# A change to a kernel

A Trainium2 kernel in Tile. Each change is traced through the code before it is run; then its result is given, and at the end why.

## The inputs

From the reference program:

~~~python
D_MODEL = 1024
BATCH = 1
SEQ = 1024
DEPTH = 2
HEAD_DIM = 64
N_A_LAYERS = DEPTH // 2
N_B_LAYERS = DEPTH - N_A_LAYERS
MAIN_W = (3 * D_MODEL) // 4
DIFF_HEADS = MAIN_W // (2 * HEAD_DIM)
DIFF_W = DIFF_HEADS * 2 * HEAD_DIM
SB_HEADS = MAIN_W // HEAD_DIM
SB_W = SB_HEADS * HEAD_DIM
MEM_HEADS = 4
MEM_LEN = 256
MEM_W = D_MODEL - MAIN_W
MEM_HEAD_DIM = MEM_W // MEM_HEADS
MIX_W = DIFF_W + MEM_W
A_IN = 3 * DIFF_W + MEM_W + MIX_W
B_IN = SB_W + MEM_W + MIX_W
ROPE_DIM = HEAD_DIM // 4
ROPE_THETA = 500000.0
BLOCK = 128
EPS = 1e-6
kernel_name = "yoco_diffattn_stickbreak_memory_hybrid"
_drawn_inputs = setup_inputs
def setup_inputs(seed: int = 0) -> dict:
    key = jax.random.key(seed)
    ks = jax.random.split(key, 24)
    nrm = lambda k, shape: jax.random.normal(k, shape, jnp.float32)
    gain = lambda k, shape: 1.0 + 0.02 * nrm(k, shape)
    s_in = D_MODEL ** -0.5
    return {
        "x": nrm(ks[0], (BATCH, SEQ, D_MODEL)),
        "mem": nrm(ks[1], (BATCH, MEM_LEN, D_MODEL)),
        "positions": jnp.broadcast_to(jnp.arange(SEQ, dtype=jnp.int32), (BATCH, SEQ)),
        "a_norm": gain(ks[2], (N_A_LAYERS, D_MODEL)),
        "a_w_in": nrm(ks[3], (N_A_LAYERS, D_MODEL, A_IN)) * s_in,
        "a_q_norm": gain(ks[4], (N_A_LAYERS, HEAD_DIM)),
        "a_k_norm": gain(ks[5], (N_A_LAYERS, HEAD_DIM)),
        "a_lambda_q1": 0.1 * nrm(ks[6], (N_A_LAYERS, HEAD_DIM)),
        "a_lambda_k1": 0.1 * nrm(ks[7], (N_A_LAYERS, HEAD_DIM)),
        "a_lambda_q2": 0.1 * nrm(ks[8], (N_A_LAYERS, HEAD_DIM)),
        "a_lambda_k2": 0.1 * nrm(ks[9], (N_A_LAYERS, HEAD_DIM)),
        "a_subln": gain(ks[10], (N_A_LAYERS, 2 * HEAD_DIM)),
        "a_w_out": nrm(ks[11], (N_A_LAYERS, MIX_W, D_MODEL)) * (MIX_W ** -0.5),
        "kv_norm": gain(ks[12], (D_MODEL,)),
        "w_kv_shared": nrm(ks[13], (D_MODEL, 2 * SB_W)) * s_in,
        "b_norm": gain(ks[14], (N_B_LAYERS, D_MODEL)),
        "b_w_in": nrm(ks[15], (N_B_LAYERS, D_MODEL, B_IN)) * s_in,
        "b_w_out": nrm(ks[16], (N_B_LAYERS, MIX_W, D_MODEL)) * (MIX_W ** -0.5),
        "mem_norm": gain(ks[17], (DEPTH, D_MODEL)),
        "mem_w_kv": nrm(ks[18], (DEPTH, D_MODEL, 2 * MEM_W)) * s_in,
        "mem_q_norm": gain(ks[19], (DEPTH, MEM_HEAD_DIM)),
        "mem_k_norm": gain(ks[20], (DEPTH, MEM_HEAD_DIM)),
    }
def setup_inputs(seed=0):
    import zlib
    import numpy as np
    out = dict(_drawn_inputs(seed))
    spreads = {}
    factors = {'a_norm': 3.328,
     'a_q_norm': 7.348,
     'a_k_norm': 6.316,
     'a_lambda_q1': 5.236,
     'a_lambda_k2': 8.0,
     'a_subln': 6.139,
     'kv_norm': 8.0,
     'b_norm': 8.0,
     'mem_norm': 8.0,
     'mem_q_norm': 8.0,
     'mem_k_norm': 8.0}
    for name, (base, spread) in spreads.items():
        noise = np.random.default_rng([zlib.crc32(name.encode()), seed]).standard_normal(out[name].shape)
        drawn = base * np.exp(spread * noise) if base else spread * noise
        out[name] = __import__('jax').numpy.asarray(drawn.astype(out[name].dtype))
    for name, factor in factors.items():
        out[name] = (out[name] * factor).astype(out[name].dtype)
    return out
~~~

## The kernel

This version passes the check below. Parts that the changes do not touch are left out, as marked.

~~~python
from contextlib import ExitStack
import concourse.bass as bass
import concourse.tile as tile
from concourse import mybir
from concourse._compat import with_exitstack
from concourse.masks import make_identity
F32 = mybir.dt.float32
F32R = mybir.dt.float32r
BF16 = mybir.dt.bfloat16
AF = mybir.ActivationFunctionType
ALU = mybir.AluOpType
AX = mybir.AxisListType
PSUM = bass.MemoryType.PSUM
# ... lines 14 to 20 left out
def _parts(value, bits, n):
    import math
    out = []
    for _ in range(n):
        m, e = math.frexp(value)
        q = math.ldexp(math.floor(m * 2 ** bits), e - bits)
        out.append(q)
# ... lines 28 to 32 left out
def trunk(ctx: ExitStack, tc: tile.TileContext, xT, memT, pos, gains, vecs, wA, wAm, wAg, wAo,
          wB, wBm, wBg, wBo, wM, invf, out):
    nc = tc.nc
    P = 128
    V, S, G, T = nc.vector, nc.scalar, nc.gpsimd, nc.tensor
    cst = ctx.enter_context(tc.tile_pool(name="cst", bufs=1))
    hp = ctx.enter_context(tc.tile_pool(name="hp", bufs=2))
    wp = ctx.enter_context(tc.tile_pool(name="wp", bufs=11))
    rawp = ctx.enter_context(tc.tile_pool(name="rawp", bufs=4))
    kp = ctx.enter_context(tc.tile_pool(name="kp", bufs=3))
    vp = ctx.enter_context(tc.tile_pool(name="vp", bufs=3))
    qp = ctx.enter_context(tc.tile_pool(name="qp", bufs=6))
    ep = ctx.enter_context(tc.tile_pool(name="ep", bufs=4))
    wtp = ctx.enter_context(tc.tile_pool(name="wtp", bufs=2))
    wk = ctx.enter_context(tc.tile_pool(name="wk", bufs=2))
    sm = ctx.enter_context(tc.tile_pool(name="sm", bufs=4))
    slp = ctx.enter_context(tc.tile_pool(name="slp", bufs=5))
    drp = ctx.enter_context(tc.tile_pool(name="drp", bufs=1, space=bass.MemoryType.DRAM))
    psc = ctx.enter_context(tc.tile_pool(name="psc", bufs=3, space=PSUM))
# ... lines 52 to 58 stand in the diff
    identR = cst.tile([P, P], F32R, name="identR")
    V.tensor_copy(identR, identF)
    maskA = cst.tile([P, 512], BF16, name="maskA")
    V.memset(maskA, 0.0)
    G.affine_select(out=maskA[:, 384:], in_=maskA[:, 384:], pattern=[[-1, P]], compare_op=ALU.is_ge, fill=NEG,
                    base=0, channel_multiplier=1)
    onesD = cst.tile([P, 1], F32, name="onesD")
    V.memset(onesD, 1.0 / 1024.0)
    onesV = cst.tile([P, 1], F32, name="onesV")
    V.memset(onesV, 1.0 / 128.0)
    mhalf = cst.tile([P, 8], F32, name="mhalf")
    V.memset(mhalf, -0.5)
    gn = cst.tile([P, 41], F32, name="gn")
    nc.scalar.dma_start(gn, gains)
# ... lines 73 to 77 left out
    def tt(eng, out_, a, b, op):
        eng.tensor_tensor(out_, a, b, op)
    def urgent(off=HP):
        return tc.high_priority(offset=off)
# ... lines 82 to 84 left out
    def load_w(src, n, gcols=(), way="pool"):
        raw = rawp.tile([P, 384], F32, name="raw", tag="raw")
        nc.sync.dma_start(raw[:, :n], src)
        w = wp.tile([P, 2, 384], F32R, name="w", tag="w")
        if way == "vector" and gcols:
            for a, b, g in gcols:
                S.activation(w[:, 0, a:b], raw[:, a:b], AF.Copy, scale=g)
                V.scalar_tensor_tensor(w[:, 1, a:b], raw[:, a:b], g, w[:, 0, a:b].bitcast(F32),
                                       ALU.mult, ALU.subtract)
            return w
        for a, b, g in gcols:
            G.tensor_scalar(raw[:, a:b], raw[:, a:b], g, 0.0, ALU.mult, ALU.add)
        if way == "pool":
            G.tensor_scalar(w[:, 0, :n], raw[:, :n], 1.0, 0.0, ALU.mult, ALU.add)
        else:
            S.copy(w[:, 0, :n], raw[:, :n])
        tt(V if way == "vector" else G, w[:, 1, :n], raw[:, :n], w[:, 0, :n].bitcast(F32), ALU.subtract)
        return w
    def load_packed(src, gbase=None, way="pool"):
        ws = []
        flat = src.rearrange("p k m -> p (k m)")
        for i, k0 in enumerate((0, 3, 6)):
# ... lines 107 to 110 left out
            ws.append(load_w(flat[:, k0 * P:(k0 + n) * P], n * P, gc, way))
        return lambda part, kt: ws[kt // 3][:, part, (kt % 3) * P:(kt % 3 + 1) * P]
# ... lines 113 to 115 left out
    def squares(a, x, first):
        if first:
            S.activation(a[:, 0, :], x, AF.Square)
        else:
            S.activation(a[:, 1, :], x, AF.Square)
            tt(V, a[:, 0, :], a[:, 0, :], a[:, 1, :], ALU.add)
    def load_x(src, c, gbase, l, hs, pool, m, st=None):
        st = {} if st is None else st
        def piece(i):
# ... lines 125 to 129 left out
            xs = pool.tile([P, m, 512], F32, name="xs", tag="wT" if pool is wtp else "e")
            nc.sync.dma_start(xs, src[:, m * i:m * i + m, :])
            for j in range(m):
# ... lines 133 to 135 left out
                if gbase is None:
                    S.copy(h[:, 0, kt, :], xs[:, j, :])
                    tt(V, h[:, 1, kt, :], xs[:, j, :], h[:, 0, kt, :].bitcast(F32), ALU.subtract)
                else:
                    g = gn[:, gbase + kt:gbase + kt + 1]
                    S.activation(h[:, 0, kt, :], xs[:, j, :], AF.Copy, scale=g)
                    V.scalar_tensor_tensor(h[:, 1, kt, :], xs[:, j, :], g, h[:, 0, kt, :].bitcast(F32),
                                           ALU.mult, ALU.subtract)
# ... lines 144 to 151 left out
        def rows():
# ... lines 153 to 156 left out
            S.copy(rb[:, c * 512:(c + 1) * 512], t)
# ... lines 158 to 166 left out
    def rope_tables():
# ... lines 168 to 172 left out
        tt(V, ang.rearrange("p (b f) -> p b f", f=8), pf[:, :8].unsqueeze(2).broadcast_to([P, 8, 8]),
# ... lines 174 to 177 left out
        V.tensor_scalar(m, m, MAGIC, None, ALU.subtract)
# ... lines 179 to 181 left out
        V.tensor_scalar(n, n, MAGIC, None, ALU.subtract)
# ... lines 183 to 190 left out
        S.activation(cs, ra, AF.Sin, scale=-1.0, bias=hpi)
# ... lines 192 to 196 left out
        for qk in range(2):
            gv = vb[:, qk, :]
            for half in range(2):
                sl = slice(half * 8, half * 8 + 8)
                so = slice(8 - half * 8, 16 - half * 8)
                tt(V, cg[:, :, qk, sl], cs3, gv[:, sl].unsqueeze(1).broadcast_to([P, 8, 8]), ALU.mult)
                tt(V, sg[:, :, qk, sl], nsn3 if half == 0 else sn3,
                   gv[:, so].unsqueeze(1).broadcast_to([P, 8, 8]), ALU.mult)
    nlam = cst.tile([P, 1], F32, name="nlam")
    def lambdas():
# ... lines 207 to 210 left out
        for i in range(2):
            tt(V, t[:, i, :], lv[:, 2 * i, :], lv[:, 2 * i + 1, :], ALU.mult)
        V.tensor_reduce(d, t, AX.X, ALU.add)
        S.activation(d, d, AF.Exp)
        tt(V, nlam, d[:, 1:2], d[:, 0:1], ALU.subtract)
        V.tensor_scalar(nlam, nlam, LAMBDA_INIT, None, ALU.subtract)
    def new_nat():
        return wk.tile([P, 10, 64], F32R, name="nat", tag="nat", bufs=3)
    def head_rs(ps, ng, er):
        sq = wk.tile([P, 256], F32, name="sq", tag="sq")
        S.activation(sq[:, :ng * 64], ps[:, :ng * 64], AF.Square, scale=0.125)
        ss = sm.tile([P, 4], F32, name="ss", tag="ss")
        V.tensor_reduce(ss[:, :ng], sq[:, :ng * 64].rearrange("p (g d) -> p g d", d=64), AX.X, ALU.add)
        V.tensor_scalar(ss[:, :ng], ss[:, :ng], er, None, ALU.add)
        rsqrt_pool(ss[:, :ng], ng)
        return ss
    def split_qk(A4, scale=None):
# ... lines 228 to 230 left out
        if scale is None:
            S.copy(nat[:, 0:4:3, :], A4[:, 0, :, :])
            S.copy(kh, kd)
        else:
            S.activation(nat[:, 0:4:3, :], A4[:, 0, :, :], AF.Copy, scale=scale)
            S.activation(kh, kd, AF.Copy, scale=scale)
        for i, (lo, hi) in enumerate(((1, 0), (8, 4))):
            o, a, h = nat[:, lo:lo + 2, :], A4[:, i, :, :], nat[:, hi:hi + 4:3, :].bitcast(F32)
            if scale is None:
                tt(G, o, a, h, ALU.subtract)
            else:
                V.scalar_tensor_tensor(o, a, scale, h, ALU.mult, ALU.subtract)
        return nat
    C512, C384, C256 = 648, 489, 327
    def mixed(main, fill):
        r = []
        tm, tf = sum(c for c, _ in main) or 1, sum(c for c, _ in fill) or 1
        i = j = 0
        dm = df = 0.0
        while i < len(main) or j < len(fill):
            if j >= len(fill) or (i < len(main) and dm / tm <= df / tf):
                r.append(main[i])
                i, dm = i + 1, dm + main[i][0]
            else:
                r.append(fill[j])
                j, df = j + 1, df + fill[j][0]
        return r
    def merge(main, fill):
        for _, f in mixed(main, fill):
            f()
    def mm3(o, a, b, first, last):
        T.matmul(o, a[0], b[0], start=first, stop=False)
        T.matmul(o, a[0], b[1], start=False, stop=False)
        T.matmul(o, a[1], b[0], start=False, stop=last)
    def P_chunks(u, b, hs):
        st = {}
        def go(kt):
            if kt == 0:
                st["ps"] = ppj.tile([P, 512], F32, name="pq", tag="pj")
            h, tok, w = hs[b // 4], slice((b % 4) * P, (b % 4 + 1) * P), u.ws[kt]
            mm3(st["ps"][:, :u.n], (h[:, 0, kt, tok], h[:, 1, kt, tok]), (w[:, 0, :u.n], w[:, 1, :u.n]),
                kt == 0, kt == 7)
            if kt == 7:
                u.evac(b, st["ps"])
        c = C384 if u.n == 384 else C256
        return [(c, lambda kt=kt: go(kt)) for kt in range(8)]
    def first_P(u, hs):
        st = []
        def go(kt):
            if kt == 0:
                st.extend(psc.tile([P, 512], F32, name="pq0", tag="sc") for _ in range(3))
                st.append(ptr.tile([P, 512], F32, name="pq0", tag="tr"))
            for b in range(4):
                h, tok, w = hs[0], slice(b * P, (b + 1) * P), u.ws[kt]
                mm3(st[b][:, :u.n], (h[:, 0, kt, tok], h[:, 1, kt, tok]), (w[:, 0, :u.n], w[:, 1, :u.n]),
                    kt == 0, kt == 7)
        def ev(b):
            u.evac(b, st[b])
        return [(4 * C384, lambda kt=kt: go(kt)) for kt in range(8)], [(0, lambda b=b: ev(b)) for b in range(4)]
    silu = {}
    def gate_chunks(l, t, wf, hs, c):
        st = {}
        def go(kt):
            if kt == 0:
                st["ps"] = ppj.tile([P, 512], F32, name="pg", tag="pj")
            f, h, ps = wf[t], hs[c], st["ps"]
            mm3(ps, (f(0, kt), f(1, kt)), (h[:, 0, kt, :], h[:, 1, kt, :]), kt == 0, kt == 7)
            if kt < 7:
                return
            tok = slice(c * 512, c * 512 + 512)
            sl = silu[(l, t, c)] = slp.tile([P, 512], F32, name="sl", tag="sl")
            if l == 0:
                tt(V, sl, ps, rb[:, tok], ALU.mult)
                S.activation(ps, sl, AF.Abs)
                S.activation(ps, ps, AF.Tanh, scale=0.5)
                for o in (0, 256):
                    e = wk.tile([P, 256], F32, name="ge", tag="tmp")
                    G.tensor_scalar(e, sl[:, o:o + 256], 0.0, None, ALU.min)
                    S.activation(e, e, AF.Exp)
                    V.scalar_tensor_tensor(e, ps[:, o:o + 256], 1.0, e, ALU.add, ALU.mult)
                    V.scalar_tensor_tensor(sl[:, o:o + 256], e, 0.5, sl[:, o:o + 256], ALU.mult, ALU.mult)
            else:
                tt(V, sl, ps, rb[:, tok], ALU.mult)
                S.activation(ps, sl, AF.Sigmoid)
                tt(V, sl, sl, ps, ALU.mult)
        return [(C512, lambda kt=kt: go(kt)) for kt in range(8)]
    def silu_cols(l, t, c):
        return silu[(l, t, c // 2)][:, c % 2 * 256:c % 2 * 256 + 256]
    def T_chunks(u, b):
        def keys():
# ... lines 321 to 325 left out
            with urgent():
                S.copy(u.k[b // 4][:, :, o:o + P], t[:, :384].rearrange("p (g t) -> p g t", g=3))
        def queries():
            nat = u.nat.pop(b)
# ... lines 330 to 333 left out
            with urgent():
                S.copy(q, t[:, :256].rearrange("p (g t) -> p g t", g=2))
# ... lines 336 to 340 left out
    def scores(u, c, b, i):
# ... lines 342 to 344 left out
        sc = psc.tile([P, 512], F32, name="sc", tag="sc")
        m = max(n, 256)
        T.matmul(sc[:, :m], q[:, c, :], k[:, c, :m], start=True, stop=False)
        T.matmul(sc[:, :m], q[rows, c, :], k[rows, 2, :m], start=False, stop=True)
        return sc[:, :n]
    def scores_cost(n):
        return 2 * 0.4245 * max(n, 256) + 30
    def to_wT(w, nk, wT, qo, k0=0):
# ... lines 353 to 356 left out
        hi = wT[:, 0, k0:k0 + nk, qo:qo + P]
        with urgent():
            S.copy(hi, t3)
            tt(V, wT[:, 1, k0:k0 + nk, qo:qo + P], t3, hi.bitcast(F32), ALU.subtract)
    def new_wT(n):
        return [wtp.tile([P, 2, 4, 256], F32R, name="wT", tag="wT") for _ in range(n)]
    def causal_wT(u, b, key):
        cc = b // 2
        ng = (2 * cc + 2 + 3) // 4
        def go(g):
            if b % 2 == 0 and g == 0:
                u.wT = new_wT(ng)
                k = 2 * cc + 1
                G.memset(u.wT[k // 4][:, :, k % 4, 0:P].bitcast(F32), 0.0)
            n = min(4, b + 1 - 4 * g)
            to_wT(u.w[key][:, g * 512:g * 512 + n * P], n, u.wT[g], (b % 2) * P)
            if g == (b + 4) // 4 - 1:
                u.w.pop(key)
        return [(109 * min(4, b + 1 - 4 * g), lambda g=g: go(g)) for g in range((b + 4) // 4)]
# ... lines 376 to 382 left out
    def halves(l, t, c, P0, P1):
        tmp = wk.tile([P, 256], F32, name="tmp", tag="tmp")
        y = wk.tile([P, 256], F32, name="y", tag="y")
        S.copy(tmp[0:64, :], P0[64:128, :])
        S.copy(tmp[64:128, :], P1[0:64, :])
        tt(V, y[0:64, :], P0[0:64, :], tmp[0:64, :], ALU.add)
        tt(V, y[64:128, :], P1[64:128, :], tmp[64:128, :], ALU.add)
        tt(G, y, y, silu_cols(l, t, c), ALU.mult)
        yh = y_split(l, c // 2)
        o = slice(c % 2 * 256, c % 2 * 256 + 256)
        S.copy(yh[:, 0, t, o], y)
        tt(G, yh[:, 1, t, o], y, yh[:, 0, t, o].bitcast(F32), ALU.subtract)
    rmem = cst.tile([P, 2], F32, name="rmem")
    ermem = cst.tile([P, 2], F32, name="ermem")
    class MemUnit:
        n = 256
# ... lines 399 to 435 stand in the diff
                        T.matmul(ms[:, b:b + 1], st["acc"][:, b * P:(b + 1) * P], onesD, start=True, stop=True)
# ... lines 437 to 449 stand in the diff
            def stats():
                self.km = kp.tile([P, 6, 256], F32R, name="km", tag="k")
# ... lines 452 to 459 stand in the diff
                    tt(V, A3, A3, vb[:, 3 + 2 * l, :].unsqueeze(1).broadcast_to([P, 4, 64]), ALU.mult)
                    tt(V, A3, A3, rs[:, :4].unsqueeze(2).broadcast_to([P, 4, 64]), ALU.mult)
                    v3 = ps[:, 256:512].rearrange("p (g d) -> p g d", d=64)
                    S.activation(self.vm[:, mb, :, 0, :], v3, AF.Copy, scale=r)
                    V.scalar_tensor_tensor(self.vm[:, mb, :, 1, :], v3, r, self.vm[:, mb, :, 0, :].bitcast(F32),
                                           ALU.mult, ALU.subtract)
                    st["nat"].append(A3)
            def prep(mb, i):
                A3 = st["nat"][mb][:, 2 * i:2 * i + 2, :]
                nat = st["t", mb, i] = new_nat()
                S.copy(nat[:, 0:4, :].rearrange("p (h e) d -> p h e d", e=2),
                       A3.unsqueeze(2).broadcast_to([P, 2, 2, 64]))
                tt(V, nat[:, 4:6, :], A3, nat[:, 0:4:2, :].bitcast(F32), ALU.subtract)
            def turn(mb, i):
                nat = st["t", mb, i]
# ... lines 475 to 477 left out
                m = slice(mb * P, mb * P + P)
                S.copy(self.km[:, 2 * i:2 * i + 2, m], ta[:, :256].rearrange("p (g t) -> p g t", g=2))
                S.copy(self.km[:, 4 + i, m], ta[:, 256:384])
            return ([(0, stats)],
                    [[(c, lambda f=f, mb=mb, i=i: f(mb, i)) for mb in range(2) for i in range(2)]
                     for c, f in ((0, prep), (170, turn))])
        def evac(self, b, ps):
# ... lines 485 to 488 left out
            tt(V, A3, ps[:, :256].rearrange("p (g d) -> p g d", d=64),
               vb[:, 2 + 2 * l, :].unsqueeze(1).broadcast_to([P, 4, 64]), ALU.mult)
            tt(V, A3, A3, rs[:, :4].unsqueeze(2).broadcast_to([P, 4, 64]), ALU.mult)
            nat = new_nat()
            A4 = A.rearrange("p (a c d) -> p a c d", a=2, c=2)
            for i in range(2):
                S.copy(nat[:, 4 * i:4 * i + 4:3, :], A4[:, i, :, :])
                tt(G, nat[:, 4 * i + 1:4 * i + 3, :], A4[:, i, :, :],
                   nat[:, 4 * i:4 * i + 4:3, :].bitcast(F32), ALU.subtract)
            self.nat[b] = nat
        def T(self, b):
            def go():
                nat = self.nat.pop(b)
                ta = ptr.tile([P, 512], F32, name="ta", tag="tr")
                for h in range(4):
                    T.transpose(ta.bitcast(F32R)[:, h * P:(h + 1) * P], nat[:, 2 * h:2 * h + 2, :], identR)
                q = [qp.tile([P, 2, P], F32R, name="q", tag="q") for _ in range(2)]
                for i in range(2):
                    S.copy(q[i], ta[:, 256 * i:256 * i + 256].rearrange("p (g t) -> p g t", g=2))
                self.q[b] = q
            return [(224, go)]
        def S(self, b):
            st = {}
            def go(i):
                if i == 0:
                    st["e"] = ep.tile([P, 1032], F32, name="e", tag="e")
                    st["l"] = sm.tile([P, 4], F32, name="ls", tag="ls")
                sc = psc.tile([P, 512], F32, name="sc", tag="sc")
                q, km = self.q[b], self.km
                rows = slice(64 * i, 64 * i + 64)
                for j in range(2):
                    o = sc[:, j * 256:(j + 1) * 256]
                    T.matmul(o, q[j][:, i, :], km[:, 2 * j + i, :], start=True, stop=False)
                    T.matmul(o, q[j][rows, i, :], km[rows, 4 + j, :], start=False, stop=True)
                nm = sm.tile([P, 2], F32, name="nm", tag="nm")
                V.tensor_reduce(nm, sc.rearrange("p (h m) -> p h m", h=2), AX.X, ALU.max, negate=True)
                e, ls = st["e"][:, 512 * i:512 * i + 512], st["l"][:, 2 * i:2 * i + 2]
                for j in range(2):
                    sl = slice(j * 256, (j + 1) * 256)
                    S.activation(e[:, sl], sc[:, sl], AF.Exp, bias=nm[:, j:j + 1], accum_out=ls[:, j:j + 1])
                V.reciprocal(ls, ls)
                for j in range(2):
                    sl = slice(j * 256, (j + 1) * 256)
                    with urgent():
                        G.tensor_scalar(e[:, sl], e[:, sl], ls[:, j:j + 1], 0.0, ALU.mult, ALU.add)
                if i == 1:
                    self.q.pop(b)
                    self.w[b] = st["e"]
            return [(440, lambda i=i: go(i)) for i in range(2)]
        def W(self, b):
            def go(i):
                if b % 2 == 0 and i == 0:
                    self.wT = new_wT(2)
                to_wT(self.w[b][:, i * 512:(i + 1) * 512], 4, self.wT[i], (b % 2) * P)
                if i == 1:
                    self.w.pop(b)
            def av(i):
                t = ptr.tile([P, 512], F32, name="av", tag="tr")
                for h in range(2):
                    o = t[:, h * 256:(h + 1) * 256]
                    for kb in range(2):
                        st = self.vm[:, kb, 2 * i + h, :, :]
                        wt = self.wT[h][:, :, 2 * i + kb, :]
# ... lines 552 to 554 left out
            r = [(436, lambda i=i: go(i)) for i in range(2)]
            return r, ([(872, lambda i=i: av(i)) for i in range(2)] if b % 2 else []), []
    class DiffUnit:
# ... lines 558 to 561 left out
        def evac(self, b, ps):
            if b % 4 == 0:
                self.k.append(kp.tile([P, 3, 512], F32R, name="k", tag="k"))
                self.v.append(vp.tile([P, 4, 2, P], F32R, name="v", tag="v"))
# ... lines 566 to 571 left out
            tt(V, A4[:, :, :, 16:64], p4[:, :, :, 16:64],
               vb[:, 0:2, 16:64].unsqueeze(2).broadcast_to([P, 2, 2, 48]), ALU.mult)
            tt(V, A4[:, :, :, 0:16], p4[:, :, :, 0:16],
# ... lines 575 to 578 left out
            for s in range(2):
                tt(V, B5[:, :, :, s, :], p5[:, :, :, 1 - s, :],
                   sg[:, b, :, 8 * s:8 * s + 8].unsqueeze(2).broadcast_to([P, 2, 2, 8]), ALU.mult)
            v = self.v[b // 4][:, b % 4, :, :]
            S.activation(v[:, 0, :], ps[:, 256:384], AF.Copy, scale=r)
            V.scalar_tensor_tensor(v[:, 1, :], ps[:, 256:384], r, v[:, 0, :].bitcast(F32),
                                   ALU.mult, ALU.subtract)
            tt(V, A3[:, :, 0:16], A3[:, :, 0:16], B.rearrange("p (g d) -> p g d", g=4), ALU.add)
            tt(V, A3, A3, rs[:, :4].unsqueeze(2).broadcast_to([P, 4, 64]), ALU.mult)
# ... lines 588 to 590 left out
        def S(self, b):
# ... lines 592 to 595 left out
            def go(c, i):
# ... lines 597 to 600 left out
                if i == 0:
                    st["m"] = sm.tile([P, 2], F32, name="nmd", tag="nm")
                    st["sc"] = []
                sc = scores(self, c, b, i)
                st["sc"].append(sc)
                nm, n = st["m"], ps[i][1]
                if i < len(ps) - 1:
                    V.reduce_max(nm[:, 1:2], sc, AX.X)
                    return
                V.tensor_tensor_reduce(sc, sc, maskA[:, 512 - n:], 1.0, NEG, ALU.add, ALU.max, nm[:, 0:1])
# ... lines 611 to 613 left out
                st["e"].append(e)
                for j, (o, n) in enumerate(ps):
                    S.activation(e[:, o:o + n], st["sc"][j], AF.Exp, bias=nm[:, 0:1],
# ... lines 617 to 619 left out
                self.q.pop(b)
                es, ls = st["e"], st["l"][:, 0, :]
                if two:
                    tt(V, ls, ls, st["l"][:, 1, :], ALU.add)
# ... lines 624 to 630 left out
            return [(scores_cost(n), lambda c=c, i=i: go(c, i)) for c in range(2) for i, (o, n) in enumerate(ps)]
        def W(self, b):
# ... lines 633 to 637 left out
            def av(k0, k1):
# ... lines 639 to 641 left out
                for kb in range(k0, k1):
                    v = self.v[kb // 4][:, kb % 4, :, :]
                    wt = self.wT[kb // 4][:, :, kb % 4, :]
# ... lines 645 to 654 left out
            def fin1():
                sp = ptr.tile([P, 512], F32, name="st", tag="tr")
# ... lines 657 to 659 left out
                tt(V, rr, sp[:, :2], self.l2.pop(c), ALU.add)
# ... lines 661 to 671 left out
    class StickUnit:
# ... lines 673 to 676 left out
        def evac(self, b, ps):
            if b % 4 == 0:
                self.k.append(kp.tile([P, 3, 512], F32R, name="k", tag="k"))
                self.v.append(vp.tile([P, 4, 4, 64], F32R, name="v", tag="v"))
# ... lines 681 to 684 left out
            S.activation(v[:, 0:4:3, :], pv, AF.Copy, scale=r)
            V.scalar_tensor_tensor(v[:, 1:3, :], pv, r, v[:, 0:4:3, :].bitcast(F32), ALU.mult, ALU.subtract)
        def T(self, b):
            return T_chunks(self, b)
        def S(self, bc):
# ... lines 690 to 693 left out
            def go(i):
                if i == 0:
                    st["b"] = ep.tile([P, 1032], F32, name="be", tag="e")
                    st["u"] = ep.tile([P, 1032], F32, name="u", tag="e")
                be, u = st["b"], st["u"]
                o, n = ps[i]
                sc = scores(self, c, b, i)
                S.activation(u[:, o:o + n], sc, AF.Sigmoid, scale=-0.125)
                S.activation(be[:, o:o + n], sc, AF.Sigmoid, scale=0.125)
                if i < len(ps) - 1:
                    return
                V.memset(u[:, L:L + 1], 1.0)
                with urgent():
                    G.affine_select(out=be[:, L - P:L], in_=be[:, L - P:L], pattern=[[-1, P]],
                                    compare_op=ALU.is_gt, fill=0.0, base=0, channel_multiplier=1)
                V.tensor_tensor_scan(u[:, 0:L][:, ::-1], u[:, 0:L][:, ::-1],
                                     keep["m"][:, 1024 - L:1024][:, ::-1], 1.0, ALU.mult, ALU.max)
                tt(V, be[:, :L], be[:, :L], u[:, 1:L + 1], ALU.mult)
                self.w[bc] = be
                if c == 1:
                    self.q.pop(b)
            return [(scores_cost(n), lambda i=i: go(i)) for i, (o, n) in enumerate(ps)]
        def W(self, bc):
# ... lines 717 to 721 left out
            def av(k0, k1):
# ... lines 723 to 727 left out
                for kb in range(k0, k1):
                    v = self.v[kb // 4][:, kb % 4, 2 * c:2 * c + 2, :]
                    wt = self.wT[kb // 4][:, :, kb % 4, :]
# ... lines 731 to 739 left out
                S.copy(tmp[d, :], o[s_, :])
                tt(V, self.y[d, :], o[d, :], tmp[d, :], ALU.add)
                if c == 1:
                    tt(G, self.y, self.y, silu_cols(1, self.h, cc), ALU.mult)
                    store_y(1, self.h, cc, self.y)
            return r, [(436, lambda k=k: av(k, k + 2)) for k in range(0, b + 1, 2)], []
    def out_proj(l, c, wo):
        st = {}
        x1_st[c] = st
        def load(t):
# ... lines 750 to 752 left out
            S.copy(yh[:, 0, t:t + 2, :], ys)
            tt(V, yh[:, 1, t:t + 2, :], ys, yh[:, 0, t:t + 2, :].bitcast(F32), ALU.subtract)
        def go(m, i):
            if i == 0:
                st["f", m] = load_packed(wo[m], way="vector")
                st["ps", m] = ppj.tile([P, 512], F32, name="po", tag="pj")
                if m % 2 == 0:
                    st["res"] = vp.tile([P, 2, 512], F32, name="res", tag="v")
                    nc.sync.dma_start(st["res"], (xT[c] if l == 0 else x1_dr[c])[:, m:m + 2, :])
            f, yh, ps = st["f", m], y_split(l, c), st["ps", m]
            mm3(ps, (f(0, i), f(1, i)), (yh[:, 0, i, :], yh[:, 1, i, :]), i == 0, i == 7)
            if i == 7:
                res = st["res"][:, m % 2, :]
                tt(V, res, ps, res, ALU.add)
                if l == 0:
                    if m == 0:
                        st["a"] = kp.tile([P, 2, 512], F32, name="accs", tag="k")
                    squares(st["a"], res, m == 0)
                    if m % 2:
                        nc.sync.dma_start(x1_dr[c, :, m - 1:m + 1, :], st["res"])
                else:
                    nc.sync.dma_start(out[c, m], res)
        return ([(0, lambda t=t: load(t)) for t in (0, 2, 4)],
                [(C512, lambda m=m, i=i: go(m, i)) for m in range(8) for i in range(8)])
    def spread(a, b):
        return [x for i in range(len(a)) for x in [a[i]] + b[i * len(b) // len(a):(i + 1) * len(b) // len(a)]]
    def plan(l, mem, hs):
        wq, wg, wm = (wA, wAg, wAm) if l == 0 else (wB, wBg, wBm)
        gl = None if l == 0 else GB
        gm = () if l == 0 else [(0, 256, GB)]
# ... lines 783 to 789 stand in the diff
            return [(0, lambda: wf.__setitem__(t, load_packed(wg[t], gl)))]
        def load_u(u, ways=("pool",) * 8):
            u.ws = [None] * 8
            src, n, gb = (wm, 256, gm) if u is mem else (wq[u.h], 384, gh)
            def go(kt):
                gc = [(a, b, gn[:, g + kt:g + kt + 1]) for a, b, g in gb]
                u.ws[kt] = load_w(src[:, kt, :], n, gc, ways[kt])
            return [(0, lambda kt=kt: go(kt)) for kt in range(8)]
        def gates(t):
            return gate_chunks(l, t, wf, hs, 0) + gate_chunks(l, t, wf, hs, 1)
        for g, u in enumerate(groups):
            t = 6 if u is mem else u.h
            for b in range(8):
                n = 8 * g + b
                s = n - 3
                early = l == 0 and n < 4
                if g == 0:
                    if b == 0:
                        if l == 0:
# ... lines 809 to 820 stand in the diff
                    if l == 1 and b == 3:
                        add(fills, s, gates(0))
                elif b == 0:
# ... lines 824 to 838 stand in the diff
                    if b % 2:
                        add(ss, n, [(u, (b - 1, 0)), (u, (b, 0))])
# ... lines 841 to 848 stand in the diff
        pieces1, stats1 = load_x(xT[1], 1, GA, 0, hs0, wtp, 4)
        u.ws = []
        def w(kt):
            u.ws.append(load_w(wq[:, kt, :], 384))
        r = [(0, rope_tables)]
        for kt in range(8):
            if kt % 2 == 0:
                r.append(pieces[kt // 2])
            r.append((0, lambda kt=kt: w(kt)))
            r.append(products[kt])
        return r + more + pieces1 + stats + [(0, lambdas)], stats1
    first = {}
    def run_layer(l, mem, planned, early, tail):
        fills, ts, ss = planned
        fins = []
        lag = 2 - l
        for n in range(min(fills), max(ss) + lag + 2):
            main = list(early.get(n, []))
            ws, avs = [], []
            nf = []
            for u, a in ss.get(n - lag, []):
                r, av, fin = u.W(a)
                ws.append(r)
                avs.append(av)
                nf += fin
            sc = [u.S(a) for u, a in ss.get(n, [])]
            T_ = ts.get(n, [])
            flat = lambda x: [z for y in x for z in y]
            if l == 0:
                sc = flat(sc)
                main += flat(ws) + fins[:1] + T_ + sc[:2] + flat(avs) + sc[2:] + fins[1:]
            else:
                order = (ws[:1] + [T_] + sc[:1] + ws[1:2] + sc[1:2] + avs + sc[2:] + ws[2:])
                main += flat(order)
            fins = nf
            merge(main, fills.get(n, []) + tail.get(n, []))
        for _, f in fins:
            f()
    x1_st = {}
    hs0, hs1 = [None, None], [None, None]
    mems = [MemUnit(0), MemUnit(1)]
    NS = 8 * (NH + 1)
    def ends(l, wo):
        load0, go0 = out_proj(l, 0, wo)
        load1, go1 = out_proj(l, 1, wo)
        tail = {NS - 5: load0, NS - 3: go0[0:6] + go0[8:14], NS - 2: go0[6:8] + go0[14:24],
                NS - 1: go0[24:36], NS: load1 + go0[36:48], NS + 1: go0[48:56]}
        return tail, go0[56:], go1
# ... lines 897 to 903 stand in the diff
    merge(kv, go0 + rest[:-8])
    merge([], rest[-8:])
    merge([], p1)
    stick_mask()
    tail, go0, go1 = ends(1, wBo)
    run_layer(1, mems[1], planned, {-1: s1[:1], 0: s1[1:]}, tail)
    merge([], go0 + go1)
def _layout(inputs):
    import numpy as np
    f = {k: np.asarray(v) for k, v in inputs.items()}
    c = np.ascontiguousarray
    def kt(w):
        return w.reshape(8, 128, -1).transpose(1, 0, 2)
# ... lines 917 to 921 left out
    a["memT"] = c(kt(f["mem"][0].T))
# ... lines 923 to 930 left out
    for h in range(6):
        s = [w[:, o + k * 384 + h * 64:o + k * 384 + h * 64 + 64] for o in (0, 768) for k in (0, 1)]
        heads.append(kt(np.concatenate(s + [w[:, 1536 + h * 128:1536 + h * 128 + 128]], axis=1)))
# ... lines 934 to 939 left out
    for h in range(6):
        o = slice(h * 128, h * 128 + 128)
        heads.append(kt(np.concatenate([w[:, :768][:, o], s[:, :768][:, o], s[:, 768:][:, o]], axis=1)))
# ... lines 943 to 946 left out
    a["wM"] = c(np.stack([kt(f["mem_w_kv"][l]) for l in range(2)]))
    a["invf"] = (np.float32(500000.0) ** (-np.arange(0, 16, 2, dtype=np.float32) / np.float32(16))).astype(np.float32)
    return a
_INS = ["xT", "memT", "pos", "gains", "vecs", "wA", "wAm", "wAg", "wAo", "wB", "wBm", "wBg", "wBo", "wM", "invf"]
def kernel(**inputs):
# ... lines 952 to 959 left out
    for name in _INS:
        a = lay[name]
        arrays[f"in_{name}_dram"] = a
        args.append(nc.dram_tensor(f"in_{name}_dram", a.shape, _mybir.dt.from_np(a.dtype), kind="ExternalInput").ap())
    args.append(nc.dram_tensor("out_0_dram", (2, 8, 128, 512), _mybir.dt.from_np(_np.dtype("float32")), kind="ExternalOutput").ap())
# ... lines 965 to 970 left out
~~~

## The check

Each version is built for the chip and then run in the instruction-level simulator with its race detector on. The run must end, and the outputs must be finite and agree with the reference within bounds. A version can fail by a data race, a semaphore race, a deadlock, NaN or inf, wrong values, a read of memory that it has not written, or a refusal by the build. The simulator fills memory that was never written with NaN and refuses most reads of bytes that still belong to an earlier tile. Tile gives a tile its slot at its first write; tiles of one tag take their slots in the order in which the code first writes them, while other ready work may be reordered; a deadlock over slots is found when the kernel is built.

## Change 1, to the kernel above

~~~diff
--- before.py
+++ after.py
@@ -52,7 +52,7 @@
     ppj = ctx.enter_context(tc.tile_pool(name="ppj", bufs=2, space=PSUM))
     ptr = ctx.enter_context(tc.tile_pool(name="ptr", bufs=3, space=PSUM))
     y_dr = [drp.tile([2, 8, P, 512], F32, name=f"y_dr{l}") for l in range(2)]
-    kv_dr = drp.tile([2, P, 2, 512], F32, name="kv_dr")
+    kv_dr = drp.tile([P, 2, 512], F32, name="kv_dr")
     x1_dr = drp.tile([2, P, 8, 512], F32, name="x1_dr")
     identF = cst.tile([P, P], F32, name="identF")
     make_identity(nc, identF)
@@ -399,37 +399,35 @@
         def __init__(self, l):
             self.l = l
             self.nat, self.q, self.w = {}, {}, {}
-        def kv_products(self):
+        def kv_products(self, banks):
             l = self.l
             st = {}
-            def prep(kt):
+            def go(kt):
                 if kt == 0:
-                    st["ps"] = [psc.tile([P, 512], F32, name="pm", tag="sc") for _ in range(2)]
+                    pool, tag = banks
+                    st["ps"] = [pool.tile([P, 512], F32, name="pm", tag=tag) for _ in range(2)]
                     if l == 0:
                         st["acc"] = wk.tile([P, 256], F32, name="accm", tag="y")
-                t = st[kt] = wtp.tile([P, 8, 256], F32R, name="kvw", tag="wT")
                 x = rawp.tile([P, 384], F32, name="raw", tag="raw")[:, :256]
                 nc.sync.dma_start(x, memT[:, kt, :])
                 g = gn[:, GM + 8 * l + kt:GM + 8 * l + kt + 1]
-                S.activation(t[:, 0, :], x, AF.Copy, scale=g)
+                hm = wp.tile([P, 2, 384], F32R, name="hm", tag="w")
+                S.activation(hm[:, 0, :256], x, AF.Copy, scale=g)
+                V.scalar_tensor_tensor(hm[:, 1, :256], x, g, hm[:, 0, :256].bitcast(F32),
+                                       ALU.mult, ALU.subtract)
                 if l == 0:
                     acc = st["acc"]
-                V.scalar_tensor_tensor(t[:, 1, :], x, g, t[:, 0, :].bitcast(F32), ALU.mult, ALU.subtract)
-                if l == 0:
                     S.activation(acc if kt == 0 else x, x, AF.Square)
                     if kt:
                         tt(V, acc, acc, x, ALU.add)
-                for i in range(2):
-                    w = rawp.tile([P, 384], F32, name="raw", tag="raw")[:, :256]
-                    nc.sync.dma_start(w, wM[l, :, kt, 256 * i:256 * i + 256])
-                    S.copy(t[:, 2 + i, :], w)
-                    tt(V, t[:, 4 + i, :], w, t[:, 2 + i, :].bitcast(F32), ALU.subtract)
-            def go(kt):
-                t = st.pop(kt)
+                ws = [load_w(wM[l, :, kt, 256 * i:256 * i + 256], 256, way="vector") for i in range(2)]
                 for mb in range(2):
                     tok = slice(mb * P, mb * P + P)
-                    mm3(st["ps"][mb], (t[:, 0, tok], t[:, 1, tok]), (t[:, 2:4, :], t[:, 4:6, :]), kt == 0, kt == 7)
-            def stats():
+                    for i in range(2):
+                        mm3(st["ps"][mb][:, 256 * i:256 * i + 256], (hm[:, 0, tok], hm[:, 1, tok]),
+                            (ws[i][:, 0, :256], ws[i][:, 1, :256]),
+                            kt == 0 and i == 0, kt == 7 and i == 1)
+            def take():
                 if l == 0:
                     ms = ptr.tile([P, 512], F32, name="ms", tag="tr")
                     for b in range(2):
@@ -437,13 +435,14 @@
                     V.tensor_scalar(rmem, ms[:, :2], EPS, None, ALU.add)
                     V.tensor_scalar(ermem, rmem, EPS, None, ALU.mult)
                     rsqrt_pool(rmem, 2)
+                self.kv = []
                 for mb in range(2):
                     raw = slp.tile([P, 512], F32, name="kvp", tag="sl")
                     S.copy(raw, st["ps"][mb])
-                    nc.sync.dma_start(kv_dr[l, :, mb], raw)
-            pre = [(0, lambda kt=kt: prep(kt)) for kt in range(8)]
-            mm = [(4 * C256, lambda kt=kt: go(kt)) for kt in range(8)]
-            return pre[:2] + [x for kt in range(8) for x in mm[kt:kt + 1] + pre[kt + 2:kt + 3]] + [(20, stats)]
+                    self.kv.append(raw)
+                    if l == 1:
+                        nc.sync.dma_start(kv_dr[:, mb], raw)
+            return [(4 * C256, lambda kt=kt: go(kt)) for kt in range(8)] + [(20, take)]
         def kv_chunks(self):
             l = self.l
             st = {}
@@ -452,8 +451,10 @@
                 self.vm = vp.tile([P, 2, 4, 2, 64], F32R, name="vm", tag="v")
                 st["nat"] = []
                 for mb in range(2):
-                    ps = slp.tile([P, 512], F32, name="kvm", tag="sl")
-                    nc.sync.dma_start(ps, kv_dr[l, :, mb])
+                    ps = self.kv[mb]
+                    if l == 1:
+                        ps = slp.tile([P, 512], F32, name="kvm", tag="sl")
+                        nc.sync.dma_start(ps, kv_dr[:, mb])
                     r = rmem[:, mb:mb + 1]
                     rs = head_rs(ps, 4, ermem[:, mb:mb + 1])
                     A3 = ps[:, :256].rearrange("p (g d) -> p g d", d=64)
@@ -783,7 +784,7 @@
         gh = () if l == 0 else [(0, 128, GB), (128, 384, GKV)]
         U = DiffUnit if l == 0 else StickUnit
         groups = [U(h) for h in range(NH)] + [mem]
-        wf, fills, ts, ss, extra = {}, {}, {}, {}, {}
+        wf, fills, ts, ss = {}, {}, {}, {}
         def add(d, n, items):
             d.setdefault(n, []).extend(items)
         def load_gate(t):
@@ -809,12 +810,8 @@
                             a, e = first_P(u, hs)
                             s0, s1 = start0(u, wq[0], a, load_gate(0))
                             gs = gates(0)
-                            kv = mem.kv_products()
-                            add(fills, 0, s0 + e + gs[:8] + kv[:2])
+                            add(fills, 0, s0 + e + gs[:8])
                             add(fills, 1, gs[8:13] + s1 + gs[13:])
-                            add(extra, 1, kv[2:8])
-                            add(extra, 2, kv[8:13])
-                            add(extra, 3, kv[13:])
                         else:
                             first[l] = load_u(u, ("vector", "vector", "vector", "pool") * 2)
                             add(fills, s, load_gate(0))
@@ -824,15 +821,21 @@
                     gs = gates(t)
                     if u is mem:
                         a, (p, e) = mem.kv_chunks()
-                        add(fills, s - 1, a)
-                        gs = (p[:2] + gs[:4] + e[:1] + p[2:3] + gs[4:8] + e[1:2] + p[3:]
-                              + gs[8:12] + e[2:3] + gs[12:] + e[3:])
-                    add(fills, s, spread(gs, load_u(u)))
+                        turned = p[:2] + e[:1] + p[2:3] + e[1:2] + p[3:] + e[2:]
+                        if l == 0:
+                            kv = mem.kv_products((ppj, "pj"))
+                            add(fills, s, kv[:4] + spread(kv[4:], load_u(u)))
+                            add(fills, s + 1, a + load_gate(6) + gs[:8] + turned + gs[8:])
+                        else:
+                            add(fills, s - 1, a)
+                            add(fills, s, spread(spread(gs, turned), load_u(u)))
+                    else:
+                        add(fills, s, spread(gs, load_u(u)))
                 elif b == 4 and u is mem:
                     add(fills, s, load_gate(7) + gates(7))
                 if not early:
                     add(fills, s, P_chunks(u, b, hs))
-                if b == 5 and g + 1 < len(groups):
+                if b == 5 and g + 1 < len(groups) - (l == 0):
                     add(fills, s, load_gate(6 if groups[g + 1] is mem else groups[g + 1].h))
                 add(ts, 1 + n // 2 if early else n - 1, u.T(b))
                 if isinstance(u, StickUnit):
@@ -841,8 +844,6 @@
                         add(ss, n + 1, [(u, (b - 1, 1)), (u, (b, 1))])
                 else:
                     add(ss, 2 + n // 2 if early else n, [(u, b)])
-        for n, x in extra.items():
-            fills[n] = mixed(fills[n], x)
         return fills, ts, ss
     def start0(u, wq, products, more):
         pieces, stats = load_x(xT[0], 0, GA, 0, hs0, ep, 2)
@@ -897,7 +898,7 @@
     tail, go0, go1 = ends(0, wAo)
     run_layer(0, mems[0], plan(0, mems[0], hs0), {}, tail)
     planned = plan(1, mems[1], hs1)
-    kv = mems[1].kv_products()
+    kv = mems[1].kv_products((psc, "sc"))
     p0, s0 = load_x(x1_dr[0], 0, None, 1, hs1, ep, 2, x1_st[0])
     p1, s1 = load_x(x1_dr[1], 1, None, 1, hs1, ep, 2, x1_st[1])
     rest = p0 + go1[:24] + s0[:1] + go1[24:32] + s0[1:] + go1[32:57] + first[1] + go1[57:]
~~~

### Trace

1. The hunks in order:
 - `kv_dr` loses its layer axis and becomes `[P, 2, 512]` in DRAM.
 - `kv_products(banks)` drops the `kvw` tile (tag `wT`). It now takes `hm` and two `load_w` tiles (tag `w`, 11 slots), `raw` (4 slots) and two PSUM banks named by `banks`, and splits each 512-column product into two 256-column products.
 - `take` replaces `stats`, keeps `self.kv` (tag `sl`, 5 slots), and writes `kv_dr` only for `l == 1`.
 - `kv_chunks` reads `self.kv` directly in layer 0 and reloads in layer 1.
 - `extra` goes. The layer 0 products leave fills 0 to 3.
 - In group `mem`, layer 0 runs the products at fill s and `stats`, gate load, gates and `turned` at s+1. Layer 1 keeps `stats` at s-1 and spreads `turned` through the gates.
 - `load_gate(6)` at `b == 5` is skipped in layer 0.
 - Layer 1's products name `(psc, "sc")`.

2. Shapes. `kv_dr[:, mb]` is `[P, 512]` for both store and reload, matching `raw` and `ps`. `wM[l, :, kt, 256*i:256*i+256]` is `[128, 256]`, matching `raw[:, :256]`. `hm[:, 0, tok]` is 128 columns, and the output slice is 256 fp32 values, 1 KiB of one bank. ScalarE writes the high part and VectorE the low part, in SBUF. No engine meets a memory it cannot reach.

3. Does the second half of each bank start from clean bits? The lines give `kt == 0 and i == 0` as `first`. At kt=0, i=0, the first matmul has start=True; the Trainium skill's page on PSUM says that this clears the bits over the whole 2 KiB bank in the written quadrants, all four here. For i=1 the first matmul has start=False, finds clear bits and overwrites columns 256 to 511. Its next two add. At kt=3, both halves find set bits and add. At kt=7, i=1, stop is set; that page says it has no observable effect. One start per bank avoids the case of a second start clearing an open group.

4. Could i=1 be issued before the start? `ws` is built in order: in the code `ws[0]` is copied by ScalarE and completed by VectorE ahead of `ws[1]`. Both products are TensorE writes to one tile and keep queue order within a bank, and the page states that matmuls complete in program order. The question closes.

5. Buffer `x`. `V.scalar_tensor_tensor(hm[:, 1, :256], x, g, ...)` reads x, then `S.activation(acc if kt == 0 else x, x, AF.Square)` overwrites it. The read and the write are on different engines, but Tile's access history orders them. At kt=0 `acc` is written whole before any `tt(V, acc, acc, x, ALU.add)`. `take` then reads a complete sum.

6. When is `rmem` first read? `take` writes `rmem` and `ermem` in layer 0. Outside `take`, the readers printed are in `kv_chunks`. With NH=6, `mem` has n=48 at b=0, so s=45; `take` is at fill 45 and `stats` at fill 46. Layer 1 reads much later. `self.kv` is likewise set before its reader.

7. PSUM `pj`, 2 banks, layer 0. `go(0)` takes both. Fill 44's `P_chunks` for unit 5, b=7, ended before. Fill 45 is `kv[:4]`, then `spread(kv[4:], load_u(u))`, then `P_chunks(mem, 0)`. With 5 and 8 items, spread gives load slices 0:1, 1:3, 3:4, 4:6, 6:8, so `take` precedes the last two loads and the first new `pj` tile. The tail starts its first matmuls at 53. No `pj` request is needed to finish the products.

8. Tag `w`, 11 slots. Unit 5's eight are last read in fill 44. Each kt uses 3 and releases them at its own matmuls. At kt=7 four loads are live: 4+3=7. At fill 46, 8 loads and 3 for `load_gate(6)` make exactly 11; `load_gate(7)` at 49 gets slots after `gates(6)`. In the layer 1 merge, out_proj's three (six at a change of m) and the products' three stay within 11. The zero-cost `first[1]` loads come at fill fraction 1.0, after `take` at about 0.998, so 3+8=11 again. It fits.

9. Tag `sl`, 5 slots, layer 0. Count both of unit 5's gates, the first last read at 45 and the second at about 50; unit 4's ended by 43. Two `kvp` tiles make 4, `sl` of t=6, c=0 makes 5. The sixth is first written at the last item of `gs[8:]`. `A3` is a view of `kvp`, read by `prep`; all four preps are in `turned`, ahead of `gs[8:]`. Both `kvp` tiles are thus releasable first. In layer 1, p[3] follows gate item 11, ahead of item 15. No cycle.

10. Tag `nat`, 3 slots, layer 0, fill 46. Live may be unit 5 b=7 (turned in main of 46) and `mem` b=0 (turned at 47). p0 takes the third, so p1 needs the b=7 turn or e0, which frees p0's slot. Would e1's `tr` tile come before that turn in code order? Fill cost is near 5184+680+5184+2616=13664, so `turned` begins at 0.38. Main has W of b=4 at 436+109=545, then one fin, then T, then scores of about 1642. T's last part starts near 0.3, assuming a modest fin cost; those cost lines are left out. So T comes first. After that p0, p1, e0, p2, e1, p3 never need more than two slots.

11. Layer 1, fill 45. Unit 5 b=7 is live till 46 and b=6 is turned early in main of 45. p1 now comes after gate item 3 and e1 after item 9, later than T. e0 frees p0's slot before p2. No cycle appears.

12. Other tags. `km` (tag `k`, 3) joins unit 5's two, `vm` (tag `v`, 3) likewise; unit 4's are finished. Both exist before mem's scores at 48. `accm` holds one of two `y` slots until `take`, leaving one. `wf[6]` is filled in fill 46 before `gs[:8]` reads it, and the skipped preload is only layer 0's, since `6 < 7 - 1` is false and layer 1's `6 < 7` holds.

13. Forecast: no fault is certain on the printed lines. The riskiest new access is the second half-bank group without its own start, closed by `kt == 0 and i == 0` on the whole bank. The remaining risk is a slot cycle in `nat` or `tr` at fill 46, resting on costs partly left out. A pass is expected.

Verdict before the run: it passes the check (chance of passing: 82 in 100).

### Result

The version passed the check.

## Why change 1 passed

A near version deadlocked:

~~~text
DeadlockException: Deadlock detected!
Tile w_6428 (needed by I-6429, InstTensorCopy from kernel.py::100) is waiting for a slot of tag 'w' (without tag= or offset=, a tile's tag is its name) of pool 'wp' (bufs=11); all of that tag's slots are held by hm_6416, w_5914, w_5919, w_5924, w_6205, w_6244, w_6284, w_6333, w_6367, w_6411, w_6423.
Tile raw_6996 (needed by I-6997, InstDMACopy from kernel.py::87) is waiting for a slot of tag 'raw' (without tag= or offset=, a tile's tag is its name) of pool 'rawp' (bufs=4); all of that tag's slots are held by raw_6426, raw_6443, raw_6458, raw_6991.
[cut]
~~~

From that version to this one:

~~~diff
--- before.py
+++ after.py
@@ -824,6 +824,7 @@
                         turned = p[:2] + e[:1] + p[2:3] + e[1:2] + p[3:] + e[2:]
                         if l == 0:
-                            add(fills, s, spread(mem.kv_products((ppj, "pj")), load_u(u)))
-                            add(fills, s + 1, a + gs[:8] + turned + gs[8:])
+                            kv = mem.kv_products((ppj, "pj"))
+                            add(fills, s, kv[:4] + spread(kv[4:], load_u(u)))
+                            add(fills, s + 1, a + load_gate(6) + gs[:8] + turned + gs[8:])
                         else:
                             add(fills, s - 1, a)
@@ -835,5 +836,5 @@
                 if not early:
                     add(fills, s, P_chunks(u, b, hs))
-                if b == 5 and g + 1 < len(groups):
+                if b == 5 and g + 1 < len(groups) - (l == 0):
                     add(fills, s, load_gate(6 if groups[g + 1] is mem else groups[g + 1].h))
                 add(ts, 1 + n // 2 if early else n - 1, u.T(b))
~~~

The near version deadlocks on tag `w` of `wp`, 11 slots, in fill 45 of layer 0. Each trip of `kv_products` now takes three slots: `hm` and two `load_w` tiles. Meanwhile `load_u` tiles accumulate, held until `P_chunks(u, b, hs)`, which comes later in code order.

In the near version `spread` set nine product items against eight loads, so six loads preceded kt=7. The `b == 5` preload of gate 6 held three more until `gates(6)` in fill 46. 6+3+3=12. The message lists exactly that: `w_5914`, `w_5919`, `w_5924` (likely the gate), six from `w_6205` to `w_6411`, `hm_6416` and `w_6423`, with `w_6428` lacking a slot. The blocked `raw` slots likely follow from this.

Here `kv[:4] + spread(kv[4:], load_u(u))` puts only four loads before kt=7, and `< len(groups) - (l == 0)` drops the preload: 4+3=7. `load_gate(6)` then follows all eight loads: 8+3=11, full but fitting, and `gs[:8] + turned + gs[8:]` releases those three. Either edit alone would fit at kt=7, by count (not run).

In the kernel before the change the preload stood too; there products used `kvw` on tag `wT`, in fills 0 to 3. That all 11 slots are held is from the message. That the holders' last readers come later is from the code: the gates and `P_chunks` need `pj` tiles, and the products hold both `pj` banks until `take`. The near version gives no program for a chip.

The trace in hindsight. The forecast was right. Step 8 decided it: 4+3=7 at kt=7, then 8+3=11, both confirmed by recount. The skipped preload that step 12 noted is half of what separates this version from the near one. Step 10's claim that "T's last part starts near 0.3" rested on left-out cost lines, and step 11's "later than T" partly so; the pass settles that the build found no slot cycle in `nat` or `tr`.

To carry over. When a block moves to a pool tag that a later phase's preloads also fill, count that tag at the block's last trip and again at the loads that follow: its own tiles still held, every `spread` load already taken, and any preload whose last reader comes later.
